# A change to a kernel

A Trainium2 kernel in raw Bass. Each change is traced through the code before it is run; then its result is given, and at the end why.

## The inputs

From the reference program:

~~~python
D_MODEL = 1024
BATCH = 1
SEQ = 256
DEPTH = 1
CHUNK = 64
N_MEM = 256
EPS = 1e-6
NEG_INF = -1e30
N_NORMS = 6
BRANCH_DIM = D_MODEL // 2
N_BRANCH = 3
HEAD_DIM = 64
A_Q_HEADS = BRANCH_DIM // HEAD_DIM
A_KV_HEADS = 2
A_GROUP = A_Q_HEADS // A_KV_HEADS
A_Q_DIM = A_Q_HEADS * HEAD_DIM
A_KV_DIM = A_KV_HEADS * HEAD_DIM
WINDOW = 128
WINDOW_CHUNKS = WINDOW // CHUNK
ATT_BLOCK = 128
SGU_CHUNK = 128
SGU_GROUPS = 4
SGU_DIM = BRANCH_DIM
SGU_GROUP_DIM = SGU_DIM // SGU_GROUPS
POOL_WINDOWS = (2, 4, 8, 16)
POOL_GROUPS = 4
POOL_DIM = BRANCH_DIM
POOL_GROUP_DIM = POOL_DIM // POOL_GROUPS
IN_SIZES = (A_Q_DIM, A_KV_DIM, A_KV_DIM, SGU_DIM, SGU_DIM, POOL_DIM, N_BRANCH * D_MODEL)
IN_DIM = A_Q_DIM + 2 * A_KV_DIM + 2 * SGU_DIM + POOL_DIM + N_BRANCH * D_MODEL
MEM_HEADS = 4
MEM_HEAD_DIM = 128
MEM_DIM = MEM_HEADS * MEM_HEAD_DIM
D_FF = 4 * D_MODEL
DEPTH_2 = 2
N_A = DEPTH_2 // 2
N_B = DEPTH_2 - N_A
N_HEADS = D_MODEL // HEAD_DIM
N_META = 16
BLOCK = 128
CONV_WIDTH = 3
def setup_inputs(seed=0):
    out = dict(first_inputs(seed))
    for name, value in second_inputs(seed + 1).items():
        if name != "x":
            out[name + "_2"] = value
    return out
def setup_inputs(seed=0):
    import zlib
    import numpy as np
    out = dict(_drawn_inputs(seed))
    spreads = {}
    factors = {'attn_sinks': 8.0,
     'norm_mix_g_2': 5.196,
     'norm_ffn_g_2': 4.959,
     'ffn_conv_b_2': 8.0,
     'rw_w1_2': 8.0,
     'rw_w2_2': 8.0,
     'rw_a0_2': 4.356,
     'rw_a1_2': 4.645,
     'rw_a2_2': 4.725,
     'rw_lnx_g_2': 64.0,
     'rw_lnx_b_2': 64.0,
     'kv_norm_g_2': 26.658,
     'final_norm_g_2': 8.082}
    for name, (base, spread) in spreads.items():
        noise = np.random.default_rng([zlib.crc32(name.encode()), seed]).standard_normal(out[name].shape)
        drawn = base * np.exp(spread * noise) if base else spread * noise
        out[name] = __import__('jax').numpy.asarray(drawn.astype(out[name].dtype))
    for name, factor in factors.items():
        out[name] = (out[name] * factor).astype(out[name].dtype)
    return out
~~~

## The kernel

This version passes the check below. Parts that the changes do not touch are left out, as marked.

~~~python
from contextlib import ExitStack
import numpy as np
import concourse.bass as bass
from concourse import mybir
ALU = mybir.AluOpType
ACT = mybir.ActivationFunctionType
F32 = mybir.dt.float32
AX_X = mybir.AxisListType.X
P = 128
D = 1024
KT = D // P
S = 256
META = 16
L = S + META
RING = 8
BLK = 8 * P
EPS = 1e-6
GN_EPS = 64e-5
NEG = -1e30
GB = 4
N_QKV, N_SU, N_SV, N_PC, N_GATE = 6, 4, 4, 4, 24
N_IN = N_QKV + N_SU + N_SV + N_PC + N_GATE
FF = 4096 // P
F2 = 2816 // P
F2B = 3
STREAM = [("in", N_IN), ("branch", 12), ("out", 8), ("mem_kv", 8), ("mem_q", 4), ("mem_o", 4),
# ... lines 27 to 31 left out
FIRST = {}
# ... lines 33 to 36 left out
N_BLOCKS = _n
COLS = {}
# ... lines 39 to 45 left out
N_COLS = _n
CH = 32
LEVELS = (1, 2, 4, 8, 16)
def shape_constants():
# ... lines 50 to 52 left out
    parts = {
# ... lines 54 to 62 left out
        "scan": np.tile((np.arange(L) % CH != 0).astype(np.float32), (P, 1)),
# ... lines 64 to 75 left out
    parts["inv_cnt"] = np.tile(np.concatenate([1.0 / np.minimum(t, w) for w in (2, 4, 8, 16)]), (P, 1))
    at, n = {}, 0
    for k, v in parts.items():
        at[k] = (n, n + v.shape[1])
        n += v.shape[1]
    return np.concatenate([np.asarray(v, np.float32) for v in parts.values()], axis=1), at
CONSTS, CONST_AT = shape_constants()
class Chain:
    def __init__(self, eng, sem):
        self.eng, self.sem, self.n, self.loop = eng, sem, 0, None
    def __call__(self, ins):
        ins.then_inc(self.sem, 1)
        self.n += 1
        self.eng.wait_ge(self.sem, self.n if self.loop is None else self.loop * self.per + self.n)
    def enter(self, index, per):
        self.loop, self.per, self.base = index, per, self.n
    def leave(self, times):
        assert self.n - self.base == self.per, (self.n - self.base, self.per)
        self.loop, self.n = None, self.base + self.per * times
class Marks:
    def __init__(self, sem, names):
        self.sem, self.names, self.next = sem, names.split(), 0
    def reach(self, ins, name):
        assert self.names[self.next % len(self.names)] == name, (self.names[self.next], name)
        self.next += 1
        ins.then_inc(self.sem, 1)
    def wait(self, eng, name, it=None):
        n = self.names.index(name) + 1
        eng.wait_ge(self.sem, n if it is None else it * len(self.names) + n)
class Space:
    def __init__(self, tensor, width):
        self.t, self.width, self.at = tensor, width, 0
    def take(self, *dims):
        n = int(np.prod(dims))
        a = self.t[:, self.at:self.at + n]
        self.at += n
        assert self.at <= self.width, (self.at, self.width)
        if len(dims) == 2:
            return a.rearrange("p (a b) -> p a b", a=dims[0])
        if len(dims) == 4:
            return a.rearrange("p (a b c d) -> p a b c d", a=dims[0], b=dims[1], c=dims[2])
        if len(dims) == 3:
            return a.rearrange("p (a b c) -> p a b c", a=dims[0], b=dims[1])
        return a
def program(nc, stream, x_t, mem_t, meta_t, cols_d, consts_d, sinks_d, ws_t, b_sp, w_pool,
            w1_d, a1_d, g1_d, w2_d, a2_d, g2_d, out_t):
    with ExitStack() as ctx:
        def sem(name):
            return ctx.enter_context(nc.semaphore(name))
        ring = ctx.enter_context(nc.sbuf_tensor("ring", [P, RING, BLK], F32))
        consts = ctx.enter_context(nc.sbuf_tensor("consts", [P, CONSTS.shape[1]], F32))
        cols = ctx.enter_context(nc.sbuf_tensor("cols", [P, N_COLS], F32))
        res = ctx.enter_context(nc.sbuf_tensor("res", [P, KT, L], F32))
        small = ctx.enter_context(nc.sbuf_tensor("small", [P, 64], F32))
        rs = ctx.enter_context(nc.sbuf_tensor("rs", [P, L], F32))
        width = (212863 // 4) - (RING * BLK + CONSTS.shape[1] + N_COLS + KT * L + 64 + L) - 16
        width -= width % 8
        arena = ctx.enter_context(nc.sbuf_tensor("arena", [P, width], F32))
        ps = ctx.enter_context(nc.psum_tensor("ps", [P, 8, 512], F32))
        def const(name, rows=P):
            a, b = CONST_AT[name]
            return consts[0:rows, a:b]
        def col(name, k, rows=P):
            return cols[0:rows, COLS[name] + k:COLS[name] + k + 1]
        def col_wide(name, k, n, t):
            a = COLS[name] + k
            return cols[:, a:a + n].unsqueeze(2).to_broadcast([P, n, t])
        def over(a, n):
            return a.unsqueeze(1).to_broadcast([P, n, a.shape[1]])
        ident = const("ident")
# ... lines 146 to 200 left out
        NORM = {n: i + 1 for i, n in enumerate(
            ["mem", "in", "sgu", "out", "hm", "ym", "hf", "yf",
             "r1", "f1", "kv", "f2", "fin"])}
        def arrived(eng, b, it=None):
            v = 16 * (b // RING + 1)
            eng.wait_ge(landed[b % RING], v if it is None else it * 16 + v)
        two = Space(arena, width)
        r_y, k2, vv, lw, bb, gg, kkn = [two.take(KT, L) for _ in range(7)]
# ... lines 209 to 212 left out
        two.at = lora_at
# ... lines 214 to 220 left out
        two.at = loop_at
        TW = [P, P, META]
        AW = 4 * L
        def sq_blocks(buf, n):
            w = TW[n]
            return buf[0:w, 512 * n:512 * n + 4 * w].rearrange("p (a b) -> p a b", a=4)
        ar = two.take(2, 2, L)
        yy_at = two.at
        bt, kt_ = two.take(2, L), two.take(2, L)
        yy = arena[:, yy_at:yy_at + AW]
        exps = two.at
        cum, ep, en, epre = two.take(2, L), two.take(2, L), two.take(2, L), two.take(2, L)
        maps = arena[:, exps:exps + 2048].rearrange("p (c e j) -> p c e j", c=8, e=4)
        eh = two.take(2, S)
        wu_at = two.at
        bh, kh, vst = two.take(2, S), two.take(2, S), two.take(2, L)
        wu = arena[:, wu_at:wu_at + 12 * P].rearrange("p (n e j) -> p n e j", n=3, e=4)
        lev_at = two.at
        levs = [two.take(AW) for _ in LEVELS[1:]]
        bhx, khx = [arena[:, lev_at + 2048 * i:lev_at + 2048 * (i + 1)].rearrange(
            "p (n f c j) -> p n f c j", n=2, f=4, c=4) for i in range(2)]
        s_at = two.at
        ab, tm, _ = two.take(AW), two.take(AW), two.take(9 * 256 - 2 * AW)
        states = arena[:, s_at:s_at + 9 * 256].rearrange("p (c e j) -> p c e j", c=9, e=4)
        tmt, rb, ak, rk = two.take(AW), two.take(AW), two.take(AW), two.take(AW)
        qq = ak
        vtk, bhk, khk = two.take(3, 2, P), two.take(2, 2, P), two.take(2, 2, P)
        rhs_ = two.take(3, 4, P)
        ecs = two.take(4, 8)
        v_low = two.take(2, 4, P)
        print("two loop", two.at, width)
        three = Space(arena, width)
        hf = three.take(KT, L)
        sqb = three.take(KT, L)
        cu = three.take(4, L)
# ... lines 256 to 260 left out
        ZW = L + (L - P) + META
# ... lines 262 to 265 left out
        ZC = [0, L, L + L - P]
# ... lines 267 to 275 left out
        def tiles_of(m):
            return range(3) if 2 * m <= META else range(2)
        def top(n):
            return LEVELS[-1] if n < 2 else META // 2
        def per_level(*kinds):
            return " " + " ".join(f"{k}{m}_{n}" for m in LEVELS[1:] for k in kinds for n in tiles_of(m)) + " "
        STAGES_A = "a0_0 a0_1 a1_0 a1_1 a2_0 a2_1"
        rp = Marks(sem("chunk_pe"), "turned ends " + STAGES_A + per_level("y", "u") +
                   "akv_0 akv_1 akv_2 wu_0 wu_1 wu_2 pg_0 pg_1 "
                   "s1 s2 q_0 s3 q_1 s4 q_2 s5 s6 s7 s8 yo_0 yo_1 yo_2")
        ra = Marks(sem("chunk_act"), "exps vturned turned " + STAGES_A.replace("a", "ab") + per_level("y") +
                   "eye wu_0 wu_1 wu_2 q_0 q_1 q_2")
        rd = Marks(sem("chunk_dve"), "cum ar bk hats turned ends a0_0 a0_1 t0_0 a1_0 a1_1 t0_1 a2_0 a2_1 t0_2" + per_level("t") +
                   "akv_0 akv_1 akv_2 p_0 p_1 s1 s2 s3 s4 s5 s6 s7 s8 yo_0 yo_1 yo_2")
        rl = Marks(sem("chunk_pool"), "v " + per_level("x") + "bhx khx")
        ffc, ffs, ffm = sem("conv_tap"), sem("conv_silu"), sem("conv_product")
        k_staged, k_z, k_vt, k_vk, k_abs, k_exp, k_ln, k_zr, k_l1, k_l, k_sfx, k_arg, k_w, k_o, k_od = [
            sem("stick_" + x) for x in ("staged z vt vk abs exp ln zr l1 l sfx arg w o od").split()]
        zeroed = sem("pads_zeroed")
        CHUNK_LINKS = 5
        def take_wait(eng):
            eng.sem_inc(passed, 1)
        def gps(n, w=L):
            return ps[:, n, 0:w]
        def second_sync(sp):
            for i in range(4):
                if i < 3:
                    sp.wait_ge(norm_part, 3 * 7 + i + 1)
                else:
                    sp.wait_ge(normed, 9)
                sp.dma_start(out_t[:, 2 * i:2 * i + 2, :], hf[:, 2 * i:2 * i + 2, META:L]).then_inc(stored, 16)
            sp.wait_ge(stored, 16 * 4)
        def second_tensor(pe, mm, tiles, total):
            total(6, xm[0], KT, L, "r1", squares=(2, 9))
            pe.wait_ge(ld_l, 16 * 7)
            def lora_in(buf, w, m0, m1, bank, mark, k_mix):
                pe.wait_ge(mixed, k_mix)
                for k in range(KT):
                    last = mm(ps[0:m1 - m0, bank, 0:L], w[:, k, m0:m1], buf[:, k, :], k == 0, k == KT - 1)
                if mark:
                    pe2.reach(last, mark)
# ... lines 317 to 327 left out
            def lora_out(w, src, j0, w_b=None, src_b=None):
                for n in range(KT):
                    j = j0 + n
                    pe.wait_ge(ev["lora"], j + 1)
                    o = gps(4 + j % GB)
                    last = mm(o, w[0:src.shape[0], n * P:(n + 1) * P], src, True, w_b is None)
                    if w_b is not None:
                        last = mm(o, w_b[0:32, n * P:(n + 1) * P], src_b, False, True)
                    last.then_inc(lora_mm, 1)
# ... lines 337 to 346 left out
            def to_heads(src, bank, mark):
                for n in range(KT):
                    last = mm(ps[0:16, bank, 0:L], const("to_head")[:, n * 16:(n + 1) * 16], src[:, n, :],
                              n == 0, n == KT - 1)
                pe2.reach(last, mark)
            def from_heads(src, name, j0=0):
                for n in range(KT):
                    pe.wait_ge(ev[name], j0 + n + 1)
                    mm(gps(4 + n % GB), const("from_head")[0:16, n * P:(n + 1) * P], src[0:16, :]
                       ).then_inc(head_mm, 1)
# ... lines 357 to 365 left out
            with pe.Fori(0, 4) as it:
                chunk_tensor(pe, mm, it)
            rd.wait(pe, "yo_2", 3)
            to_heads(r_y, 4, "y_sum")
            dve2.wait(pe, "mu")
# ... lines 371 to 417 left out
        def chunk_tensor(pe, mm, it):
            tr = nc.tensor.transpose
            def head(e):
                p, q = e // 2, e % 2
                return p, q, slice(64 * p, 64 * p + 64)
            rd.wait(pe, "ar", it)
            for n in range(2):
                for q in range(2):
# ... lines 426 to 430 left out
            for q in range(2):
                tr(ps[0:META, 5, q * P:(q + 1) * P], ar[:, 0, q, S:L], ident)
                tr(ps[0:META, 5, (2 + q) * P:(3 + q) * P], vst[:, q, S:L], ident)
            rd.wait(pe, "hats", it)
            for n in range(2):
                for q in range(2):
# ... lines 437 to 443 left out
            for n in range(3):
                t0, w = n * P, TW[n]
                for p in range(2):
                    if n == 0 and p == 0:
                        ra.wait(pe, "turned", it)
                        rd.wait(pe, "ends", it)
                    elif n:
                        rd.wait(pe, f"a{n - 1}_{p}", it)
                        ra.wait(pe, f"ab{n - 1}_{p}", it)
                    if n == 2:
                        take_wait(pe)
# ... lines 455 to 464 left out
            for li, m in enumerate(LEVELS[1:]):
                for n in tiles_of(m):
                    w = TW[n]
                    rd.wait(pe, "t0_2" if li == 0 and n == 0 else f"{prev}_{n}", it)
                    rl.wait(pe, f"x{m}_{n}", it)
                    if n == 2:
# ... lines 471 to 475 left out
                for n in tiles_of(m):
                    w = TW[n]
                    ra.wait(pe, f"y{m}_{n}", it)
                    o2 = 64 if n == 2 else 0
                    if n == 2:
# ... lines 481 to 488 left out
            for n in range(3):
                w = TW[n]
                rd.wait(pe, f"t{top(n)}_{n}", it)
                if n == 2:
                    take_wait(pe)
# ... lines 494 to 497 left out
            for n in range(3):
                w = TW[n]
                rd.wait(pe, f"akv_{n}", it)
                if n == 2:
                    take_wait(pe)
                for e in range(4):
                    last = mm(ps[0:w, 3 + n, e * P:(e + 1) * P], sq_blocks(tmt, n)[:, e, :], rhs_[0:w, n, e, :])
                rp.reach(last, f"wu_{n}")
            ra.wait(pe, "wu_2", it)
            rl.wait(pe, "khx", it)
            for n in range(2):
# ... lines 509 to 514 left out
                rp.reach(last, f"pg_{n}")
            def state(c):
                rd.wait(pe, f"s{c - 1}" if c > 1 else "p_1", it)
                take_wait(pe)
                rows = slice(64, P) if c == 1 else slice(0, P)
                for e in range(4):
                    last = mm(ps[0:64, 0, 64 * e:64 * e + 64], maps[rows, c - 1, e, :], states[rows, c - 1, e, :])
                rp.reach(last, f"s{c}")
            def queries(n):
                w = TW[n]
                for e in range(4):
                    p, q, r = head(e)
                    o = ps[0:64, 1 + n, e * w:(e + 1) * w]
                    mm(o, wu[0:w, n, e, 0:64], sq_blocks(rb, n)[:, e, :], True, False)
                    last = mm(o, const("ident")[:, r], ar[:, 1, q, n * P:n * P + w], False, True)
                rp.reach(last, f"q_{n}")
            state(1)
            for c in range(2, 9):
                state(c)
                if c < 5:
                    queries(c - 2)
            rd.wait(pe, "s8", it)
            for n in range(3):
                w = TW[n]
                ra.wait(pe, f"q_{n}", it)
                for e in range(4):
                    p, q, r = head(e)
# ... lines 542 to 551 left out
        def qb(n):
            w = TW[n]
            return qq[:, 512 * n:512 * n + 4 * w].rearrange("p (a b) -> p a b", a=4)
        def stick_units(eng, turn):
            turn(0, None)
            turn(1, None)
            with eng.Fori(0, 2) as it:
                turn(2, it)
                turn(3, it)
            for t in range(6, 10):
                turn(t, None)
        def unit(eng, s, u, it):
            if u >= 0:
                eng.wait_ge(s, u + 1 if it is None else it * 2 + (u + 1))
# ... lines 566 to 607 left out
        def load_lora(act):
            for dst, src in ((w1s, w1_d), (a1s, a1_d), (g1s, g1_d), (w2s[0:64, :], w2_d), (a2s[0:64, :], a2_d),
                             (g2s, g2_d[0:P, :]), (g2t[0:32, :], g2_d[P:160, :])):
                act.dma_start(dst, src).then_inc(ld_l, 16)
        def second_scalar(act, link, f, root, squares_of_res):
# ... lines 613 to 628 left out
                    ins = f(bb[:, n, :], src, ACT.Sigmoid, bias=col("a0", n))
                else:
                    ins = cp(gg[:, n, :], src)
                ins.then_inc(ev["lora"], 1)
            dve2.wait(act, "kk_floor")
            act2m.reach(f(s16a[0:16, :], s16a[0:16, :], ACT.Sqrt), "kk_root")
            with act.Fori(0, 4) as it:
                chunk_scalar(act, it)
            dve2.wait(act, "var")
            f(s16a[0:16, :], s16a[0:16, :], ACT.Sqrt).then_inc(y_root, 1)
            for n in range(KT):
                act.wait_ge(ev["exp_kk"], GB + 16 + n + 1)
                ins = f(kkn[:, n, :], kkn[:, n, :], ACT.Identity, scale=col("lnx_g", n), bias=col("lnx_b", n))
                ins.then_inc(lnx, 1)
            squares_of_res(sqb, res, ev["rw_o"], GB, 2)
# ... lines 644 to 651 left out
        def ffn_scalar(act, f, root, name, layer, which):
# ... lines 653 to 657 left out
            def pair(m, it=None):
                for s in (2 * m, 2 * m + 1):
                    add = (lambda v: v) if it is None else (lambda v: it * 8 + v)
                    addp = (lambda v: v) if it is None else (lambda v: it * 4 + v)
                    act.wait_ge(used, add(b + s + 1))
                    act.wait_ge(ffm, addp(m0 + m + 1))
                    if it is None:
                        sc, bi = cols[:, wc + s:wc + s + 1], cols[:, bc + s:bc + s + 1]
                    else:
                        sc, bi = cols[:, bass.ds(it * 8 + (wc + s), 1)], cols[:, bass.ds(it * 8 + (bc + s), 1)]
                    f(cu[:, s % 4, :], gps(s % GB), ACT.Identity, scale=sc, bias=bi).then_inc(ffc, 1)
                act.wait_ge(ev[name + "_up"], add(GB + 2 * m + 1))
                f(cu[:, (2 * m) % 4, :], cu[:, (2 * m) % 4, :], ACT.Silu).then_inc(ffs, 1)
            with act.Fori(0, 5) as it:
                for m in range(4):
                    pair(m, it)
            for m in (20, 21):
                pair(m)
        def chunk_scalar(act, it):
            f, cp = nc.scalar.activation, nc.scalar.copy
            rd.wait(act, "cum", it)
            f(ep, cum, ACT.Exp)
            f(en, cum, ACT.Exp, scale=-1.0)
            f(epre, epre, ACT.Exp)
            ra.reach(f(eh, eh, ACT.Exp), "exps")
            rp.wait(act, "turned", it)
            src = ps[:, 0, :].rearrange("p (n q r j) -> p n q r j", n=2, q=2, r=2)
            for n in range(2):
                for r in range(2):
                    cp(rhs_[:, n, 2 * r:2 * r + 2, 0:64], src[:, n, :, r, :])
            ra.reach(cp(vtk[:, 0:2], ps[:, 1, :].rearrange("p (n q j) -> p n q j", n=2, q=2)), "vturned")
            ra.reach(cp(bhk, ps[:, 2, :].rearrange("p (n q j) -> p n q j", n=2, q=2)), "turned")
            for n in range(3):
                w = TW[n]
                for p in range(2):
                    rp.wait(act, f"a{n}_{p}", it)
                    ra.reach(cp(sq_blocks(ab, n)[:, 2 * p:2 * p + 2, :],
                                ps[0:w, p, 0:4 * w].rearrange("p (q k t) -> p q k t", q=2, k=2)[:, :, 0, :]),
                             f"ab{n}_{p}")
            ybank = [0, 1, 6]
            for m in LEVELS[1:]:
                for n in tiles_of(m):
                    w = TW[n]
                    rp.wait(act, f"y{m}_{n}", it)
                    ra.reach(cp(sq_blocks(yy, n), ps[0:w, ybank[n], 0:4 * w].rearrange(
                        "p (a b) -> p a b", a=4)), f"y{m}_{n}")
            ra.reach(cp(states[64:P, 0:8].rearrange("p c e j -> p (c e) j"),
                        const("ident")[64:P, 64:P].unsqueeze(1).to_broadcast([64, 32, 64])), "eye")
            for n in range(3):
                w = TW[n]
                rp.wait(act, f"wu_{n}", it)
                ra.reach(cp(wu[0:w, n], ps[0:w, 3 + n, :].rearrange("p (a b) -> p a b", a=4)), f"wu_{n}")
            for n in range(3):
                w = TW[n]
                rp.wait(act, f"q_{n}", it)
                ra.reach(cp(qb(n)[0:64], ps[0:64, 1 + n, 0:4 * w].rearrange("p (a b) -> p a b", a=4)), f"q_{n}")
        def stick_scalar(act, f, t, it):
            if t <= 7:
                u, b = t, t % 2
# ... lines 717 to 719 left out
                unit(act, k_z, u, it)
                f(ee[b], ps[:, 2 * b:2 * b + 2, 0:ZW], ACT.Abs, scale=0.125).then_inc(k_abs, 1)
                unit(act, k_abs, u, it)
                f(ee[b], ee[b], ACT.Exp, scale=-1.0).then_inc(k_exp, 1)
                unit(act, k_exp, u, it)
                f(ee[b], ee[b], ACT.Ln, bias=one_c).then_inc(k_ln, 1)
            if 1 <= t <= 8:
                u, b = t - 1, (t - 1) % 2
                unit(act, k_arg, u, it)
                f(ee[b], zs[b], ACT.Exp).then_inc(k_w, 1)
        def second_vector(dve, link, v, tt, stt, ts, inverse_root, residual, normed_to, take):
            cpv = v.tensor_copy
# ... lines 732 to 759 left out
            pe2.wait(dve, "kk_sum")
            dve2.reach(ts(s16a[0:16, :], ps[0:16, 4, 0:L], 1e-24, None, ALU.max), "kk_floor")
            pe2.wait(dve, "rk_sum")
            link(cpv(s16b[0:16, :], ps[0:16, 5, 0:L]))
            act2m.wait(dve, "kk_root")
            dve2.reach(v.reciprocal(s16a[0:16, :], s16a[0:16, :]), "kk_inv")
            def heads_times(dst, src, name, mm0, op=ALU.mult, ext=None):
                for n in range(KT):
                    dve.wait_ge(head_mm, mm0 + n + 1)
                    if ext is not None:
                        ext(n)
                    tt(dst[:, n, :], src[:, n, :], gps(4 + n % GB), op).then_inc(ev[name], 1)
            heads_times(kkn, kkn, "exp_kk", 0)
            dve.wait_ge(ev["exp_kk"], GB + 8)
            dve2.reach(tt(bb, kkn, bb, ALU.mult), "kkn")
            dve2.wait(dve, "kkn")
            v.memset(ecs, 0.0)
            link(v.memset(v_low, 0.0))
            with dve.Fori(0, 4) as it:
                link.enter(it, CHUNK_LINKS)
                chunk_vector(dve, link, it, v, tt, stt, cpv)
                link.leave(4)
            rd.wait(dve, "yo_2", 3)
            pe2.wait(dve, "y_sum")
            dve2.reach(ts(s16a[0:16, :], ps[0:16, 4, 0:L], 1.0 / 64, None, ALU.mult), "mu")
            heads_times(kkn, r_y, "exp_kk", 8, ALU.subtract)
            dve.wait_ge(ev["exp_kk"], GB + 16)
            dve2.reach(tt(lw, kkn, kkn, ALU.mult), "yc_sq")
# ... lines 788 to 797 left out
            def add_to_res(name, per):
                for j in range(KT):
                    dve.wait_ge(used, FIRST[name] + per * (j + 1))
                    tt(res[:, j, :], res[:, j, :], gps(j % GB), ALU.add).then_inc(ev[name], 1)
# ... lines 802 to 818 left out
            normed_to(hf, 13, L, 9)
        def ffn_vector(dve, link, tt, stt, normed_to, add_to_res, name, layer, which):
            dve.wait_ge(ev["rw_o" if layer == 0 else "sb_o"], GB + 8)
            link(tt(hf, res[:], col_wide("ffn_g", 8 * layer, KT, L), ALU.mult))
# ... lines 823 to 825 left out
            def pair(m, it=None):
                add = (lambda x: x) if it is None else (lambda x: it * 8 + x)
                addp = (lambda x: x) if it is None else (lambda x: it * 4 + x)
                for s in (2 * m, 2 * m + 1):
                    dve.wait_ge(ffc, add(layer * 2 * F2 + s + 1))
                    for back, tap in ((1, 1), (2, 0)):
                        at = wc + tap * 2 * F2 + s
                        w = cols[:, at:at + 1] if it is None else cols[:, bass.ds(it * 8 + at, 1)]
                        c = cu[:, s % 4, back:L]
                        ins = stt(out=c, in0=ps[:, s % GB, 0:L - back], scalar=w, in1=c, op0=ALU.mult,
                                  op1=ALU.add)
                        if back == 1:
                            link(ins)
                        else:
                            ins.then_inc(ev[name + "_up"], 1)
                dve.wait_ge(ev[name + "_up"], add(GB + 2 * m + 2))
                dve.wait_ge(ffs, addp(layer * F2 + m + 1))
                dst = act2[:, m, :] if it is None else act2[:, bass.ds(it * 4 + m, 1), :]
                tt(dst, cu[:, (2 * m) % 4, :], cu[:, (2 * m + 1) % 4, :], ALU.mult).then_inc(ffm, 1)
# ... lines 845 to 848 left out
                link.leave(5)
            for m in (20, 21):
                pair(m)
            add_to_res(name + "_down", F2B)
        def masks(name, w, n):
            return const(name, w)[:, 0:w].unsqueeze(1).to_broadcast([w, n, w])
        def chunk_vector(dve, link, it, v, tt, stt, cpv):
            two_ = bass.ds(it * 2, 2)
            for q in range(2):
                link(v.tensor_tensor_scan(cum[:, q, :], const("scan"),
                                          lw[:, bass.ds(it * 2 + q, 1), :].rearrange("p a b -> p (a b)"),
                                          0.0, ALU.mult, ALU.add))
            tt(epre, cum, lw[:, two_, :], ALU.subtract)
            c4 = cum[:, :, 0:S].rearrange("p q (c t) -> p q c t", c=8)
            rd.reach(tt(eh.rearrange("p q (c t) -> p q c t", c=8),
                        c4[:, :, :, CH - 1:CH].to_broadcast([P, 2, 8, CH]), c4, ALU.subtract), "cum")
            ra.wait(dve, "exps", it)
            stt(out=ar[:, 0], in0=kkn[:, two_, :], scalar=-1.0, in1=epre, op0=ALU.mult, op1=ALU.mult)
            rd.reach(tt(ar[:, 1], r_y[:, two_, :], ep, ALU.mult), "ar")
            tt(bt, bb[:, two_, :], en, ALU.mult)
            rd.reach(tt(kt_, k2[:, two_, :], en, ALU.mult), "bk")
            tt(bh, bb[:, two_, 0:S], eh, ALU.mult)
            rd.reach(tt(kh, k2[:, two_, 0:S], eh, ALU.mult), "hats")
            rp.wait(dve, "turned", it)
            cpv(khk, ps[:, 3, :].rearrange("p (n q j) -> p n q j", n=2, q=2))
            last = ps[0:META, 5, :].rearrange("p (k q r j) -> p k q r j", k=2, q=2, r=2)
            for r in range(2):
                cpv(rhs_[0:META, 2, 2 * r:2 * r + 2, 0:64], last[:, 0, :, r, :])
            rd.reach(cpv(vtk[0:META, 2], ps[0:META, 5, 256:512].rearrange("p (q j) -> p q j", q=2)), "turned")
            rp.wait(dve, "ends", it)
            rd.reach(cpv(ecs[0:64], ps[0:64, 4, 0:32].rearrange("p (e c) -> p e c", e=4)), "ends")
            for n in range(3):
                w = TW[n]
                for p in range(2):
                    rp.wait(dve, f"a{n}_{p}", it)
                    ab_rb = ps[0:w, p, 0:4 * w].rearrange("p (q k t) -> p q k t", q=2, k=2)
                    ak_rk = ps[0:w, 2 + p, 0:4 * w].rearrange("p (q k t) -> p q k t", q=2, k=2)
                    def half(buf):
                        return sq_blocks(buf, n)[:, 2 * p:2 * p + 2, :]
                    tt(half(ak), ak_rk[:, :, 0, :], masks("chunk_strict", w, 2), ALU.mult)
                    tt(half(rk), ak_rk[:, :, 1, :], masks("chunk_incl", w, 2), ALU.mult)
                    tt(half(tm), ps[0:w, 4 + p, 0:2 * w].rearrange("p (q t) -> p q t", q=2),
                       masks("level1t", w, 2), ALU.mult)
                    ra.wait(dve, f"ab{n}_{p}", it)
                    rd.reach(tt(half(rb), ab_rb[:, :, 1, :], masks("chunk_incl", w, 2), ALU.mult), f"a{n}_{p}")
                link(tt(sq_blocks(tmt, n), sq_blocks(ab, n), masks("level1", w, 4), ALU.mult))
                tt(sq_blocks(tm, n), sq_blocks(tm, n), masks("ident", w, 4), ALU.add)
                rd.reach(tt(sq_blocks(tmt, n), sq_blocks(tmt, n), masks("ident", w, 4), ALU.add), f"t0_{n}")
            tt(maps, const("ident")[:, 0:64].unsqueeze(1).unsqueeze(1).to_broadcast([P, 8, 4, 64]),
               ecs.rearrange("p e c -> p c e").unsqueeze(3).to_broadcast([P, 8, 4, 64]), ALU.mult)
            uabank, ubbank = [2, 4, 7], [3, 5, 7]
            for m in LEVELS[1:]:
                for n in tiles_of(m):
                    w = TW[n]
                    o2 = 64 if n == 2 else 0
                    rp.wait(dve, f"u{m}_{n}", it)
                    if m != top(n):
                        tt(sq_blocks(tm, n), sq_blocks(tm, n),
# ... lines 907 to 909 left out
                                ALU.add), f"t{m}_{n}")
            for n in range(3):
                w = TW[n]
                rp.wait(dve, f"akv_{n}", it)
                rd.reach(cpv(rhs_[0:w, n, :, 64:P], ps[0:w, n, 0:256].rearrange("p (a b) -> p a b", a=4)),
                         f"akv_{n}")
            for n in range(2):
                rp.wait(dve, f"pg_{n}", it)
                at = maps[:, 4 * n:4 * n + 4].rearrange("p c e j -> p e c j")
                rd.reach(tt(at, at, ps[:, 4 * n:4 * n + 4, 0:256].rearrange("p e (c j) -> p e c j", c=4), ALU.add),
                         f"p_{n}")
            for c in range(1, 9):
                rp.wait(dve, f"s{c}", it)
                rd.reach(cpv(states[0:64, c], ps[0:64, 0, 0:256].rearrange("p (e j) -> p e j", e=4)), f"s{c}")
            for n in range(3):
                w = TW[n]
                rp.wait(dve, f"yo_{n}", it)
                take_wait(dve)
                rd.reach(cpv(r_y[:, two_, n * P:n * P + w],
                             ps[:, 5 + n, 0:2 * w].rearrange("p (q t) -> p q t", q=2)), f"yo_{n}")
        def stick_vector(dve, t, it, v, tt, stt, ts, cpv):
            diag = [(ZC[i], min(P, L - i * P)) for i in range(3)]
            rest = [(P, L), (L + P, L + P + META)]
# ... lines 933 to 947 left out
            if t <= 7:
                unit(dve, k_ln, t, it)
                unit(dve, k_zr, t, it)
                stt(out=ll[b], in0=ll[b], scalar=-1.0, in1=ee[b], op0=ALU.mult,
                    op1=ALU.subtract).then_inc(k_l1, 1)
                unit(dve, k_l1, t, it)
                for a, w in diag:
# ... lines 955 to 957 left out
            if t >= 2:
                u = t - 2
                unit(dve, k_o, u, it)
                dst = oT[:, u, :] if it is None else oT[:, bass.ds(it * 2 + u, 1), :]
                if it is not None:
                    take_wait(dve)
                cpv(dst, ps[:, 6, 0:L]).then_inc(k_od, 1)
        def second_gpsimd(pool, link, g):
            with pool.Fori(0, 4) as it:
                rd.wait(pool, "cum", it)
                rl.reach(g.tensor_copy(vst, vv[:, bass.ds(it * 2, 2), :]), "v")
                for li, m in enumerate(LEVELS[1:]):
                    for n in tiles_of(m):
                        w = TW[n]
                        if li == 0:
                            ra.wait(pool, f"ab{n}_1", it)
                        rl.reach(g.tensor_tensor(sq_blocks(levs[li], n), sq_blocks(ab, n),
                                                 const(f"level{m}", w)[:, 0:w].unsqueeze(1).to_broadcast(
                                                     [w, 4, w]), ALU.mult), f"x{m}_{n}")
                g.tensor_copy(v_low[:, :, :, 64:P], vtk[:, 0:2].rearrange("p n q (r j) -> p n (q r) j", r=2))
                chunk_of = const("chunk_incl")[:, CH - 1:P:CH].unsqueeze(1).unsqueeze(3)
                rp.wait(pool, "y16_1", it)
                ra.wait(pool, "turned", it)
                for dst, src, mark in ((bhx, bhk, "bhx"), (khx, khk, "khx")):
                    for n in range(2):
                        last = g.tensor_tensor(
                            dst[:, n], src[:, n].rearrange("p q (r j) -> p (q r) j", r=2).unsqueeze(2)
                            .to_broadcast([P, 4, 4, 64]), chunk_of.to_broadcast([P, 4, 4, 64]), ALU.mult)
                    rl.reach(last, mark)
            pool.wait_ge(zeroed, 1)
            pool.wait_ge(ev["sb_q"], GB + KT)
            for u in range(2):
                stage_unit(pool, g, u, None)
            with pool.Fori(0, 3) as it:
                for u in (2, 3):
                    stage_unit(pool, g, u, it)
        def stage_unit(pool, g, u, it):
            b = u % 2
            unit(pool, k_z, u - 2, it)
            at = slice(u, u + 1) if it is None else bass.ds(it * 2 + u, 1)
            if it is not None:
                take_wait(pool)
            g.tensor_copy(kst[:, b:b + 1, 0:L], kT[:, at, :])
            g.tensor_copy(vs2[:, b:b + 1, 0:L], vT[:, at, :])
            g.tensor_copy(qst[:, b:b + 1, :], qT[:, at, :]).then_inc(k_staged, 1)
# ... lines 1003 to 1021 left out
        def _(pe):
            def mm(out, lhs, rhs, start=True, stop=True):
                return nc.tensor.matmul(out, lhs, rhs, start=start, stop=stop)
            def tiles(name, b0, n, rhs, t, j0=0, ev_sem=None, norm=None):
                e = ev_sem or ev[name]
                def body(s, it=None):
                    b, j = b0 + s, j0 + s
                    arrived(pe, b, it)
                    pe.wait_ge(e, j + 1 if it is None else it * RING + (j + 1))
                    for k in range(KT):
                        if norm and s == 0:
                            slice_done(norm_part, normed, norm, k)
                        last = mm(ps[:, j % GB, 0:t], ring[:, b % RING, k * P:(k + 1) * P], rhs[:, k, :],
                                  k == 0, k == KT - 1)
                    last.then_inc(used, 1)
# ... lines 1037 to 1043 left out
            def slice_done(part, whole, which, k):
                if k in (0, 2, 4):
                    pe.wait_ge(part, 3 * which[0] + k // 2 + 1)
                elif k == 6:
                    pe.wait_ge(whole, which[1])
            def total(bank, src, n, t, which, matrix="mean", squares=None):
                for k in range(n):
                    if squares:
                        slice_done(sq_part, sqd, squares, k)
                    last = mm(ps[:, bank, 0:t], const(matrix), src[:, k, :], k == 0, k == n - 1)
                last.then_inc(summed, 1)
# ... lines 1055 to 1221 left out
        def _(act):
            link = Chain(act, act_chain)
            f = nc.scalar.activation
            def root(bank, t, scale=1.0, which=0):
                act.wait_ge(summed, which)
                f(rs[:, 0:t], ps[:, bank, 0:t], ACT.Sqrt, bias=eps_c, scale=scale).then_inc(rooted, 1)
            for dst, src in ((sink_sb, sinks_d), (wst, ws_t), (wpl, w_pool), (bsp[0:1, :], b_sp),
                             (res[:, :, 0:META], meta_t)):
# ... lines 1230 to 1253 left out
            for e in range(8):
                link(f(sc1[:, e, :], sc1[:, e, :], ACT.Exp, bias=small[:, 16 + e:17 + e],
                       accum_out=small[:, 24 + e:25 + e]))
            f(small[:, 32:40], small[:, 32:40], ACT.Exp).then_inc(at_p, 1)
            act.wait_ge(at_m, 2)
            for e in range(8):
# ... lines 1260 to 1282 left out
            def squares_of_y(name, n, t, g, sc, sqv=None, ybuf=None, n0=0):
                for j in range(n):
                    act.wait_ge(ev[name], GB + j + 1)
                    ins = f(sq2(sqv)[:, j, :], sq2(ybuf, 1)[:, j, :], ACT.Square)
                    if j < n - 1:
                        link(ins)
                    else:
                        ins.then_inc(sqd, 1)
                        act.wait_ge(sqd, sc)
                for j in range(n):
                    last = f(sq2(ybuf, 1)[:, j, :], sq2(ybuf, 1)[:, j, :], ACT.Copy, scale=col(g[0], g[1] + j))
                last.then_inc(yg_done, 1)
            def squares_of_res(dst, src, done, n0, per=1):
                for i in range(4):
                    act.wait_ge(done, n0 + per * (i + 1))
                    f(dst[:, 2 * i:2 * i + 2, :], src[:, 2 * i:2 * i + 2, :], ACT.Square).then_inc(
                        sq_part if i < 3 else sqd, 1)
            def sq2(x, d=0):
                return x if x is not None else (y1 if d else sq)
# ... lines 1302 to 1338 left out
            def inverse_root(which, t):
                dve.wait_ge(rooted, which)
                link(v.reciprocal(rs[:, 0:t], rs[:, 0:t]))
            def residual(which, t, x, yv, up=None):
                dve.wait_ge(yg_done, up)
                inverse_root(which, t)
                for i in range(4):
                    c = slice(2 * i, 2 * i + 2)
                    link(tt(yv[:, c, :], yv[:, c, :], over(rs[:, 0:t], 2), ALU.mult))
                    tt(x[:, c, :], x[:, c, :], yv[:, c, :], ALU.add).then_inc(res_up, 1)
                dve.wait_ge(res_up, 4 * up)
            def normed_to(dst, which, t, n):
                inverse_root(which, t)
                for i in range(4):
                    part = dst[:, 2 * i:2 * i + 2, :]
                    tt(part, part, over(rs[:, 0:t], 2), ALU.mult).then_inc(norm_part if i < 3 else normed, 1)
# ... lines 1355 to 1435 left out
            def take(name, b, n, dst, t, per=1):
                for j in range(n):
                    dve.wait_ge(used, b + per * (j + 1))
                    v.tensor_copy(dst[:, j, :], ps[:, j % GB, 0:t]).then_inc(ev[name], 1)
# ... lines 1440 to 1508 left out
def blocks_of(w):
    k, n = w.shape
    kt = k // P
    b = w.reshape(kt, P, n // P, P).transpose(2, 1, 0, 3)
    return b.reshape(n // P, P, kt * P)
def deep_blocks(w, per):
    b = blocks_of(w)
    n = b.shape[0]
    out = np.zeros((n, P, per * BLK), w.dtype)
    out[:, :, :b.shape[2]] = b
    return out.reshape(n, P, per, BLK).transpose(0, 2, 1, 3).reshape(n * per, P, BLK)
def feature_tiles(x):
    return np.ascontiguousarray(x.T.reshape(-1, P, x.shape[0]).transpose(1, 0, 2))
def columns(*vectors):
    return [np.asarray(v).reshape(-1, P).T for v in vectors]
def kernel(**a):
# ... lines 1525 to 1557 left out
    ins = {
        "stream": stream, "x_t": feature_tiles(a["x"][0]), "mem_t": feature_tiles(a["mem"][0]),
        "meta_t": feature_tiles(a["meta_tokens_2"]), "cols": np.ascontiguousarray(cols),
        "consts": CONSTS, "sinks": np.tile(a["attn_sinks"], (P, 1)),
# ... lines 1562 to 1568 left out
    args = [nc.dram_tensor("in_" + n, v.shape, mybir.dt.from_np(v.dtype), kind="ExternalInput").ap()
            for n, v in ins.items()]
    out = nc.dram_tensor("out_t", (P, KT, S), F32, kind="ExternalOutput").ap()
# ... lines 1572 to 1576 left out
~~~

## The check

Each version is built for the chip and then run in the instruction-level simulator with its race detector on. The run must end, and the outputs must be finite and agree with the reference within bounds. A version can fail by a data race, a semaphore race, a deadlock, NaN or inf, wrong values, a read of memory that it has not written, or a refusal by the build. The simulator fills memory that was never written with NaN and refuses most reads of bytes that still belong to an earlier tile.

## Change 1, to the kernel above

~~~diff
--- before.py
+++ after.py
@@ -228,9 +228,7 @@
         yy_at = two.at
         bt, kt_ = two.take(2, L), two.take(2, L)
         yy = arena[:, yy_at:yy_at + AW]
-        exps = two.at
         cum, ep, en, epre = two.take(2, L), two.take(2, L), two.take(2, L), two.take(2, L)
-        maps = arena[:, exps:exps + 2048].rearrange("p (c e j) -> p c e j", c=8, e=4)
         eh = two.take(2, S)
         wu_at = two.at
         bh, kh, vst = two.take(2, S), two.take(2, S), two.take(2, L)
@@ -245,7 +243,9 @@
         tmt, rb, ak, rk = two.take(AW), two.take(AW), two.take(AW), two.take(AW)
         qq = ak
         vtk, bhk, khk = two.take(3, 2, P), two.take(2, 2, P), two.take(2, 2, P)
+        rhs_at = two.at
         rhs_ = two.take(3, 4, P)
+        maps = [arena[:, at:at + 1024].rearrange("p (c e j) -> p c e j", c=4, e=4) for at in (rhs_at, yy_at)]
         ecs = two.take(4, 8)
         v_low = two.take(2, 4, P)
         print("two loop", two.at, width)
@@ -283,16 +283,17 @@
         rp = Marks(sem("chunk_pe"), "turned ends " + STAGES_A + per_level("y", "u") +
                    "akv_0 akv_1 akv_2 wu_0 wu_1 wu_2 pg_0 pg_1 "
                    "s1 s2 q_0 s3 q_1 s4 q_2 s5 s6 s7 s8 yo_0 yo_1 yo_2")
-        ra = Marks(sem("chunk_act"), "exps vturned turned " + STAGES_A.replace("a", "ab") + per_level("y") +
+        ra = Marks(sem("chunk_act"), "vturned turned " + STAGES_A.replace("a", "ab") + per_level("y") +
                    "eye wu_0 wu_1 wu_2 q_0 q_1 q_2")
-        rd = Marks(sem("chunk_dve"), "cum ar bk hats turned ends a0_0 a0_1 t0_0 a1_0 a1_1 t0_1 a2_0 a2_1 t0_2" + per_level("t") +
+        rd = Marks(sem("chunk_dve"), "ar bk hats turned ends a0_0 a0_1 t0_0 a1_0 a1_1 t0_1 a2_0 a2_1 t0_2" + per_level("t") +
                    "akv_0 akv_1 akv_2 p_0 p_1 s1 s2 s3 s4 s5 s6 s7 s8 yo_0 yo_1 yo_2")
         rl = Marks(sem("chunk_pool"), "v " + per_level("x") + "bhx khx")
+        decays_summed, decays_up = sem("decays_summed"), sem("decays_up")
         ffc, ffs, ffm = sem("conv_tap"), sem("conv_silu"), sem("conv_product")
         k_staged, k_z, k_vt, k_vk, k_abs, k_exp, k_ln, k_zr, k_l1, k_l, k_sfx, k_arg, k_w, k_o, k_od = [
             sem("stick_" + x) for x in ("staged z vt vk abs exp ln zr l1 l sfx arg w o od").split()]
         zeroed = sem("pads_zeroed")
-        CHUNK_LINKS = 5
+        CHUNK_LINKS = 6
         def take_wait(eng):
             eng.sem_inc(passed, 1)
         def gps(n, w=L):
@@ -518,7 +519,8 @@
                 take_wait(pe)
                 rows = slice(64, P) if c == 1 else slice(0, P)
                 for e in range(4):
-                    last = mm(ps[0:64, 0, 64 * e:64 * e + 64], maps[rows, c - 1, e, :], states[rows, c - 1, e, :])
+                    last = mm(ps[0:64, 0, 64 * e:64 * e + 64], maps[(c - 1) // 4][rows, (c - 1) % 4, e, :],
+                              states[rows, c - 1, e, :])
                 rp.reach(last, f"s{c}")
             def queries(n):
                 w = TW[n]
@@ -632,8 +634,10 @@
                 ins.then_inc(ev["lora"], 1)
             dve2.wait(act, "kk_floor")
             act2m.reach(f(s16a[0:16, :], s16a[0:16, :], ACT.Sqrt), "kk_root")
-            with act.Fori(0, 4) as it:
+            decays_scalar(act, 0)
+            with act.Fori(0, 3) as it:
                 chunk_scalar(act, it)
+            chunk_scalar(act, 3, True)
             dve2.wait(act, "var")
             f(s16a[0:16, :], s16a[0:16, :], ACT.Sqrt).then_inc(y_root, 1)
             for n in range(KT):
@@ -673,13 +677,15 @@
                     pair(m, it)
             for m in (20, 21):
                 pair(m)
-        def chunk_scalar(act, it):
+        def decays_scalar(act, t):
+            f = nc.scalar.activation
+            act.wait_ge(decays_summed, t + 1)
+            f(ep, cum, ACT.Exp)
+            f(epre, epre, ACT.Exp)
+            f(en, cum, ACT.Exp, scale=-1.0)
+            f(eh, eh, ACT.Exp).then_inc(decays_up, 1)
+        def chunk_scalar(act, it, last_turn=False):
             f, cp = nc.scalar.activation, nc.scalar.copy
-            rd.wait(act, "cum", it)
-            f(ep, cum, ACT.Exp)
-            f(en, cum, ACT.Exp, scale=-1.0)
-            f(epre, epre, ACT.Exp)
-            ra.reach(f(eh, eh, ACT.Exp), "exps")
             rp.wait(act, "turned", it)
             src = ps[:, 0, :].rearrange("p (n q r j) -> p n q r j", n=2, q=2, r=2)
             for n in range(2):
@@ -707,6 +713,8 @@
                 w = TW[n]
                 rp.wait(act, f"wu_{n}", it)
                 ra.reach(cp(wu[0:w, n], ps[0:w, 3 + n, :].rearrange("p (a b) -> p a b", a=4)), f"wu_{n}")
+            if not last_turn:
+                decays_scalar(act, it + 1)
             for n in range(3):
                 w = TW[n]
                 rp.wait(act, f"q_{n}", it)
@@ -763,6 +771,9 @@
             link(cpv(s16b[0:16, :], ps[0:16, 5, 0:L]))
             act2m.wait(dve, "kk_root")
             dve2.reach(v.reciprocal(s16a[0:16, :], s16a[0:16, :]), "kk_inv")
+            decays_vector(dve, link, 0, v, tt)
+            v.memset(ecs, 0.0)
+            link(v.memset(v_low, 0.0))
             def heads_times(dst, src, name, mm0, op=ALU.mult, ext=None):
                 for n in range(KT):
                     dve.wait_ge(head_mm, mm0 + n + 1)
@@ -773,12 +784,11 @@
             dve.wait_ge(ev["exp_kk"], GB + 8)
             dve2.reach(tt(bb, kkn, bb, ALU.mult), "kkn")
             dve2.wait(dve, "kkn")
-            v.memset(ecs, 0.0)
-            link(v.memset(v_low, 0.0))
-            with dve.Fori(0, 4) as it:
+            with dve.Fori(0, 3) as it:
                 link.enter(it, CHUNK_LINKS)
                 chunk_vector(dve, link, it, v, tt, stt, cpv)
-                link.leave(4)
+                link.leave(3)
+            chunk_vector(dve, link, 3, v, tt, stt, cpv, True)
             rd.wait(dve, "yo_2", 3)
             pe2.wait(dve, "y_sum")
             dve2.reach(ts(s16a[0:16, :], ps[0:16, 4, 0:L], 1.0 / 64, None, ALU.mult), "mu")
@@ -852,17 +862,18 @@
             add_to_res(name + "_down", F2B)
         def masks(name, w, n):
             return const(name, w)[:, 0:w].unsqueeze(1).to_broadcast([w, n, w])
-        def chunk_vector(dve, link, it, v, tt, stt, cpv):
-            two_ = bass.ds(it * 2, 2)
+        def decays_vector(dve, link, t, v, tt):
             for q in range(2):
                 link(v.tensor_tensor_scan(cum[:, q, :], const("scan"),
-                                          lw[:, bass.ds(it * 2 + q, 1), :].rearrange("p a b -> p (a b)"),
+                                          lw[:, bass.ds(t * 2 + q, 1), :].rearrange("p a b -> p (a b)"),
                                           0.0, ALU.mult, ALU.add))
-            tt(epre, cum, lw[:, two_, :], ALU.subtract)
+            tt(epre, cum, lw[:, bass.ds(t * 2, 2), :], ALU.subtract)
             c4 = cum[:, :, 0:S].rearrange("p q (c t) -> p q c t", c=8)
-            rd.reach(tt(eh.rearrange("p q (c t) -> p q c t", c=8),
-                        c4[:, :, :, CH - 1:CH].to_broadcast([P, 2, 8, CH]), c4, ALU.subtract), "cum")
-            ra.wait(dve, "exps", it)
+            tt(eh.rearrange("p q (c t) -> p q c t", c=8), c4[:, :, :, CH - 1:CH].to_broadcast([P, 2, 8, CH]),
+               c4, ALU.subtract).then_inc(decays_summed, 1)
+        def chunk_vector(dve, link, it, v, tt, stt, cpv, last_turn=False):
+            two_ = bass.ds(it * 2, 2)
+            dve.wait_ge(decays_up, it + 1)
             stt(out=ar[:, 0], in0=kkn[:, two_, :], scalar=-1.0, in1=epre, op0=ALU.mult, op1=ALU.mult)
             rd.reach(tt(ar[:, 1], r_y[:, two_, :], ep, ALU.mult), "ar")
             tt(bt, bb[:, two_, :], en, ALU.mult)
@@ -894,8 +905,6 @@
                 link(tt(sq_blocks(tmt, n), sq_blocks(ab, n), masks("level1", w, 4), ALU.mult))
                 tt(sq_blocks(tm, n), sq_blocks(tm, n), masks("ident", w, 4), ALU.add)
                 rd.reach(tt(sq_blocks(tmt, n), sq_blocks(tmt, n), masks("ident", w, 4), ALU.add), f"t0_{n}")
-            tt(maps, const("ident")[:, 0:64].unsqueeze(1).unsqueeze(1).to_broadcast([P, 8, 4, 64]),
-               ecs.rearrange("p e c -> p c e").unsqueeze(3).to_broadcast([P, 8, 4, 64]), ALU.mult)
             uabank, ubbank = [2, 4, 7], [3, 5, 7]
             for m in LEVELS[1:]:
                 for n in tiles_of(m):
@@ -913,9 +922,17 @@
                 rp.wait(dve, f"akv_{n}", it)
                 rd.reach(cpv(rhs_[0:w, n, :, 64:P], ps[0:w, n, 0:256].rearrange("p (a b) -> p a b", a=4)),
                          f"akv_{n}")
+            rp.wait(dve, "wu_2", it)
             for n in range(2):
+                last = tt(maps[n], const("ident")[:, 0:64].unsqueeze(1).unsqueeze(1).to_broadcast([P, 4, 4, 64]),
+                   ecs[:, :, 4 * n:4 * n + 4].rearrange("p e c -> p c e").unsqueeze(3).to_broadcast(
+                       [P, 4, 4, 64]), ALU.mult)
+            link(last)
+            for n in range(2):
+                if n == 1 and not last_turn:
+                    decays_vector(dve, link, it + 1, v, tt)
                 rp.wait(dve, f"pg_{n}", it)
-                at = maps[:, 4 * n:4 * n + 4].rearrange("p c e j -> p e c j")
+                at = maps[n].rearrange("p c e j -> p e c j")
                 rd.reach(tt(at, at, ps[:, 4 * n:4 * n + 4, 0:256].rearrange("p e (c j) -> p e c j", c=4), ALU.add),
                          f"p_{n}")
             for c in range(1, 9):
@@ -964,7 +981,8 @@
                 cpv(dst, ps[:, 6, 0:L]).then_inc(k_od, 1)
         def second_gpsimd(pool, link, g):
             with pool.Fori(0, 4) as it:
-                rd.wait(pool, "cum", it)
+                pool.wait_ge(decays_summed, it + 1)
+                pool.wait_ge(rp.sem, it * len(rp.names))
                 rl.reach(g.tensor_copy(vst, vv[:, bass.ds(it * 2, 2), :]), "v")
                 for li, m in enumerate(LEVELS[1:]):
                     for n in tiles_of(m):
~~~

### Trace

1. Hunks in order.
- Arena: `exps` goes. `maps` becomes two 1024-element views, one at `rhs_at` (over `rhs_`) and one at `yy_at` (over `bt`, `kt_`, `yy`).
- Marks: `ra` loses "exps" and `rd` loses "cum". `decays_summed` and `decays_up` are added, and `CHUNK_LINKS` goes from 5 to 6.
- `state`: indexes `maps[(c - 1) // 4]`.
- ScalarE: `decays_scalar(act, 0)` before the loop, `Fori(0, 3)`, then an unrolled turn 3. The next turn's exponentials follow the `wu` copies.
- VectorE: `decays_vector(0)` and the `ecs`/`v_low` memsets move before `heads_times`. The loop is 3 turns plus an unrolled one. `maps` is built after `akv`, and the next decays sit between `p_0` and `p_1`.
- GpSimd: waits on `decays_summed` and on `rp.sem`.

2. Link counts. Does a looped turn make exactly 6 links? `link(tt(sq_blocks(tmt, n)...` gives 3, `link(last)` gives 1, and the two scans in `decays_vector` give 2: 6. The old 2 + 3 = 5 matched the old constant, so the left-out lines of `chunk_vector` hold no link. The wait value is `loop * 6 + n`, and `leave(3)` sets `n` to base + 18. The unrolled turn makes 4 more with `loop` None, waiting for base + 19 to base + 22. The two scans and one memset link before the loop are counted before `enter` sets the base. The counts agree.

3. Marks. The body is traced twice on ScalarE and VectorE. `self.names[self.next % len(self.names)]` wraps, so the second tracing meets the first name again. Turn 3 waits with `it=3` give 3 * len + n, which follows three looped turns. TensorE and GpSimd keep `Fori(0, 4)`. Removed names: the printed waiters on "cum" were ScalarE and GpSimd, and on "exps" VectorE, and all three are replaced. `chunk_tensor` is partly left out; its printed waits use neither "cum" nor "exps".

4. `decays_summed` values. VectorE raises it to 1 before the loop, then to 2, 3, 4 in turns 0, 1, 2; the last turn adds none. ScalarE waits for `t + 1`: 1 before the loop, then 2, 3, 4 in turns 0 to 2. GpSimd waits for 1, 2, 3, 4. `decays_up` rises 1 to 4, and VectorE waits `it + 1` = 1, 2, 3, 4. One engine increments each and the waits are lower bounds on a count never cleared, so no other increment can meet them.

5. Could the new waits form a cycle? In turn 0 ScalarE, after `wu_2`, waits for `decays_summed` 2. VectorE gives it after `p_0`, which needs `pg_0`. TensorE's `pg` waits on `ra` "wu_2", reached before ScalarE blocks, and on "khx" from GpSimd, which needs "y16_1" and ScalarE's "turned", both earlier. The new VectorE wait on "wu_2" needs `akv_2`, already reached just above it. ScalarE's later `q_n` copies are awaited by TensorE only after `s8`. Every edge points backwards, so the order is acyclic.

6. `maps[0]` over `rhs_`: 1024 of 1536 elements, covering tiles 0 and 1. Readers of `rhs_`: the `wu` products, ending with mark `wu_2`, and VectorE waits for that before `tt(maps[n], ...)`. Could `pg` or `yo` read `rhs_`? Their operands are left out. The printed data suggests otherwise: `v_low`, `khx`, `bhx` and `wu` serve `pg`, whose first wait is on `wu_2` and `khx`. In the next turn ScalarE writes `rhs_` after `rp` "turned". TensorE gives that mark after `rd` "ar" of the next turn, which follows VectorE's wait for `yo_2`, later than `s8`. VectorE's own `akv` writes come later still.

7. `maps[1]` over `bt`, `kt_`, `yy`: 1024 of 1088. `bt`/`kt_` feed the early stage products and `yy` feeds the level `u` products. All precede `wu_2` in TensorE's queue, whose matmuls complete in program order. ScalarE's `yy` writes were awaited by TensorE for the same `u` marks. The next `bt` write is VectorE's, after its wait for `yo_2`. The area is free when written.

8. Read after write inside VectorE. `ecs` rows 0:64 are written at "ends"; TensorE waits for `rd` "ends" before giving `a0_0`, and VectorE waits for that. The `maps` product is followed by `link(last)` before the in-place add reads it. The DRAIN is no such fence, as the Trainium skill's VectorE page warns, and here a semaphore stands between. Both instructions issue on the one in-order queue and the link follows the second. Shapes: output [P, 4, 4, 64], both inputs broadcast to the same, both operands in SBUF from partition 0. The add takes one PSUM input, which VectorE allows.

9. State addressing. c = 1 reads `maps[0][64:P, 0]`; c = 4 reads `maps[0]` slot 3; c = 5 reads `maps[1]` slot 0; c = 8 slot 3. `state(1)` waits for "p_1", after both adds.

10. Early decays against current users. `cum` of turn `it` was read by ScalarE before `decays_up`, which VectorE has awaited. `epre`, `en`, `eh` are read by VectorE at the turn's head. ScalarE overwrites `ep`, `en`, `epre`, `eh` only after `decays_summed` of the next turn, incremented behind those reads and after VectorE's waits for `akv`. If the left-out "ends" lines read `ep` on TensorE, ScalarE has already waited for `wu_2`, later in that queue. With the old `maps` gone, nothing else printed lies over `cum` through `eh`: `wu` starts at `wu_at`, past `eh`, with 1536 of 1568 elements. `lw` is rewritten only after the loop ("yc_sq").

11. Can GpSimd now write `vst` while TensorE still reads `wu` over it? `decays_summed` for turn 1 fires at `p_0` of turn 0, far too early alone. The added `pool.wait_ge(rp.sem, it * len(rp.names))` requires all marks of earlier turns, the last being `yo_2`; for it = 0 it is 0. That line closes it.

12. The memsets now follow the first `decays_summed` increment, so can GpSimd write `v_low` before the memset? Its copy comes after `ra.wait(pool, "ab0_1")`; that needs TensorE's `a0_1`, which needs `rd` "ar", behind VectorE's `link(v.memset(v_low, 0.0))`. Ordered.

13. Moved earlier than `heads_times`: do `cum`, `epre`, `eh`, `ecs`, `v_low` cover live pre-loop data? The layout between `lora_at` and `loop_at` is left out. VectorE has by then awaited "kk_sum", "rk_sum" and "kk_root". ScalarE reaches "kk_root" after all its lora evictions, `gg` included, so the lora products have been read. What remains is `from_heads` reading `s16a`, whose place is not printed; it is used again after the loop, as is `s16b`. `kkn` and `bb` are among the seven persistent takes, and the decays read only `lw`. No printed line shows an overlap.

14. Builder side. `bass.ds(6, 2)` and `bass.ds(0, 1)` take plain integers, like the documented `ts(i, 128)` form. A register wait before a register-addressed operand already existed at `ra.wait(dve, "exps", it)`, and two successive register waits before one in `ffn_scalar`. The arena total does not grow.

15. Weighing. No fault was found. The riskiest access is GpSimd's early write of `vst` over `wu`, closed by the `rp.sem` wait. Next is the reuse of `rhs_`, closed by `rp.wait(dve, "wu_2", it)`. The residue is the unseen pre-loop layout and unseen operands of `pg` and `yo`. The forecast is a pass.

Verdict before the run: it passes the check (chance of passing: 84 in 100).

### Result

The version passed the check.

## Why change 1 passed

A near version failed with a data race:

~~~text
RaceCondition: Single-core race (core 0)
READ(arena) without proper synchronization with prior op WRITE(arena) which is DVE instruction #370, but this READ is only synchronized with DVE instructions through #369.
Prior Instruction I-5840 : DVE TensorTensor wait:S[chunk_pe]>=R[DVE_tmp_5837] out=[dt.float32@arena_set+35008:[[38256, 128], [1, 1024]]] in=[dt.float32@consts_set:[[3664, 128], [0, 4], [0, 4], [1, 64]], dt.float32@arena_set+36544:[[38256, 128], [1, 4], [8, 4], [0, 64]]] op=AluOpType.mult 
[cut]
~~~

From that version to this one:

~~~diff
--- before.py
+++ after.py
@@ -294,5 +294,5 @@
             sem("stick_" + x) for x in ("staged z vt vk abs exp ln zr l1 l sfx arg w o od").split()]
         zeroed = sem("pads_zeroed")
-        CHUNK_LINKS = 5
+        CHUNK_LINKS = 6
         def take_wait(eng):
             eng.sem_inc(passed, 1)
@@ -925,7 +925,8 @@
             rp.wait(dve, "wu_2", it)
             for n in range(2):
-                tt(maps[n], const("ident")[:, 0:64].unsqueeze(1).unsqueeze(1).to_broadcast([P, 4, 4, 64]),
+                last = tt(maps[n], const("ident")[:, 0:64].unsqueeze(1).unsqueeze(1).to_broadcast([P, 4, 4, 64]),
                    ecs[:, :, 4 * n:4 * n + 4].rearrange("p e c -> p c e").unsqueeze(3).to_broadcast(
                        [P, 4, 4, 64]), ALU.mult)
+            link(last)
             for n in range(2):
                 if n == 1 and not last_turn:
~~~

The easiest break is VectorE's read after its own write on `maps`. The product now sits just before the in-place `tt(at, at, ps[...], ALU.add)`. The intervening `rp.wait(dve, f"pg_{n}", it)` does not cover it, because TensorE's printed waits before `pg` are on "wu_2" and "khx", given by ScalarE and GpSimd, not on a VectorE mark after the product. `link(last)` makes VectorE wait for the second product, and its strict FIFO queue puts the first before it.

The near version lacked that link, and its count stayed 5. The message's prior write is a product with 1024 elements at +35008. Its `ecs` input at +36544 lies 1536 further, the size of `rhs_`, so it is `maps[0]`. The reader is synchronized only through #369, one short of #370. The reader's text is cut; likely it is the `p_0` add.

In the original kernel the product came before the level steps. TensorE waited for later VectorE marks such as "t16_1", and VectorE then waited for TensorE's "akv" marks, which covered it.

The rule is on the skill page: VectorE's DRAIN does not make a same-engine read-after-write safe. The near run and its repair by one link show that the checker agrees.

The trace in hindsight. Step 8 decided it: `link(last)` stands between the product and the add that reads it. Step 2 closes the matching count, 3 + 1 + 2 = 6, and the unrolled turn's 4 links. Step 15 names the `vst` write as riskiest; its `rp.sem` wait holds as step 11 says, though the near run broke at step 8's place. Step 13 rested on the left-out layout between `lora_at` and `loop_at`, and step 6 on the unseen operands of `pg` and `yo`. The pass settles both doubts for the simulator, along with step 14's plain-integer `bass.ds`; a chip run is not run.

To carry over. When a VectorE write is moved down next to a VectorE read of the same bytes, check that a wait covering that write's completion (VectorE's own wait on it or on a later VectorE compute instruction, or one through a later VectorE mark another engine awaited) or an explicit drain still stands between them, and that any per-turn link count grows with an added link.
